# A change to a kernel

A Trainium2 kernel in raw Bass. Each change is traced through the code before it is run; then its result is given, and at the end why.

## The inputs

From the reference program:

~~~python
D_MODEL = 1024
BATCH = 1
SEQ = 256
DEPTH = 4
N_MIXERS = 3
MEM_LEN = 256
BLOCK = 128
ROPE_THETA = 10000.0
NEG = -1e30
LN_EPS = 1e-5
RMS_EPS = 1e-6
A_HEADS = 16
A_KV_HEADS = 4
A_HEAD_DIM = 64
A_WINDOW = 128
LRU_WIDTH = D_MODEL
LRU_BLOCKS = 4
LRU_BLOCK_W = LRU_WIDTH // LRU_BLOCKS
LRU_CONV = 4
LRU_C = 8.0
C_HEADS = 8
C_NOPE = 128
C_ROPE = 64
C_V = 128
C_Q_RANK = 384
C_KV_RANK = 256
X_HEADS = 4
X_HEAD_DIM = D_MODEL // X_HEADS
D_FF = 2816
FFN_CONV = 3
ALPHA = (2.0 * DEPTH) ** 0.25
BETA = (8.0 * DEPTH) ** -0.25
N_A = (DEPTH + 2) // 3
N_B = (DEPTH + 1) // 3
N_C = DEPTH // 3
DEPTH_2 = 2
HEAD_DIM = 64
N_HEADS_TOTAL = D_MODEL // HEAD_DIM
N_MEM_HEADS = 4
N_MIX_HEADS = N_HEADS_TOTAL - N_MEM_HEADS
D_MIX = N_MIX_HEADS * HEAD_DIM
D_MEMQ = N_MEM_HEADS * HEAD_DIM
MEM_TOKENS = 256
CONV_WIDTH = 3
Q_BLOCK = 128
DILATED_BRANCHES = ((128, 1), (512, 4), (2048, 16))
N_MIXERS_2 = 2
N_A_LAYERS = (DEPTH_2 + 1) // 2
N_B_LAYERS = DEPTH_2 // 2
NORM_EPS = 1e-6
def setup_inputs(seed=0):
    out = dict(first_inputs(seed))
    for name, value in second_inputs(seed + 1).items():
        if name != "x":
            out[name + "_2"] = value
    return out
def setup_inputs(seed=0):
    import zlib
    import numpy as np
    out = dict(_drawn_inputs(seed))
    spreads = {}
    factors = {'a_sinks': 4.158,
     'b_conv_b': 6.776,
     'b_b_rgate': 8.0,
     'b_b_igate': 8.0,
     'c_q_norm': 8.0,
     'c_kv_norm': 8.0,
     'f_conv_b': 8.0,
     'norm_mem_2': 4.576,
     'conv_b_2': 2.719}
    for name, (base, spread) in spreads.items():
        noise = np.random.default_rng([zlib.crc32(name.encode()), seed]).standard_normal(out[name].shape)
        drawn = base * np.exp(spread * noise) if base else spread * noise
        out[name] = __import__('jax').numpy.asarray(drawn.astype(out[name].dtype))
    for name, factor in factors.items():
        out[name] = (out[name] * factor).astype(out[name].dtype)
    return out
~~~

## The kernel

This version passes the check below. Parts that the changes do not touch are left out, as marked.

~~~python
from contextlib import ExitStack, contextmanager
import concourse.bass as bass
from concourse import mybir
F32 = mybir.dt.float32
F32R = mybir.dt.float32r
ACT = mybir.ActivationFunctionType
ALU = mybir.AluOpType
AX = mybir.AxisListType.X
P = 128
SEQ = 256
TB = SEQ // P
D = 1024
KT = D // P
# ... lines 14 to 19 left out
FT = FF // P
TAPS = 3
A_HEADS, A_KV, HD = 16, 4, 64
C_HEADS, C_NOPE, C_ROPE, C_V, C_QR, C_KVR = 8, 128, 64, 128, 384, 256
X_HEADS, X_HD = 4, 256
LRU_TAPS, LRU_C = 4, 8.0
MIX_HEADS, MEM_HEADS = 12, 4
D_MIX, D_MEMQ = MIX_HEADS * HD, MEM_HEADS * HD
# ... lines 28 to 30 left out
BANK = 512
class Count:
# ... lines 33 to 35 left out
    def up(self, ins):
        ins.then_inc(self.sem, self.by)
        self.n += 1
        return self.now()
    def now(self):
        return (self, self.n, self.prog.loop is not None)
# ... lines 42 to 46 left out
        self.done = Count(prog, name)
# ... lines 48 to 68 left out
class Program:
# ... lines 70 to 91 left out
    def sbuf(self, name, shape, dt=F32):
        return self.ctx.enter_context(self.nc.sbuf_tensor(name, shape, dt))
class Split:
    def __init__(self, prog, name, tiles):
        self.hi = prog.sbuf(name + "_hi", [P, tiles, SEQ], F32R)
        self.lo = prog.sbuf(name + "_lo", [P, tiles, SEQ], F32R)
        self.ready, self.busy = [[]] * tiles, []
class WeightStream:
# ... lines 100 to 102 left out
        self.hi = prog.sbuf("w_hi", [P, RING, UNIT], F32R)
        self.lo = prog.sbuf("w_lo", [P, RING, UNIT], F32R)
# ... lines 105 to 107 left out
        self.used = Count(prog, "w_used")
# ... lines 109 to 118 left out
    def split(self):
# ... lines 120 to 124 left out
        p.act.wait(self.landed[s].at(v // RING + 1), self.used.at(v - RING + 1))
# ... lines 126 to 135 left out
    def take(self, src):
        u, p = self.next, self.prog
        self.next += 1
        s, (_, k, n) = u % RING, src.shape
        p.sp.wait(self.lo_done.at(u - RING + 1))
        self.landed[s].up(p.nc.sync.dma_start(
            self.raw[:, s, 0:k * n].rearrange("p (k n) -> p k n", k=k), src))
        self.catch_up()
        p.pe.wait(self.lo_done.at(u + 1))
        return [t[:, s, 0:k * n].rearrange("p (k n) -> p k n", k=k) for t in (self.hi, self.lo)]
def product(nc, out, stat, mov, first, last):
    nc.tensor.matmul(out, stat[0], mov[0], start=first, stop=False)
    nc.tensor.matmul(out, stat[0], mov[1], start=False, stop=False)
    return nc.tensor.matmul(out, stat[1], mov[0], start=False, stop=last)
def rows(ap, n=P):
    return ap.rearrange("(k p) n -> p k n", p=n)
class Model:
    def __init__(self, nc, ctx, t, total):
# ... lines 154 to 162 left out
        self.psum = ctx.enter_context(nc.psum_tensor("psum", [P, 8, BANK], F32))
        self.bank_free = [[] for _ in range(8)]
        self.turn = 0
        self.x_tok = p.sbuf("x_tok", [P, TB, D])
        self.n_tok = p.sbuf("n_tok", [P, TB, D])
        self.x_ready, self.n_busy = [], []
        self.normed, self.squared, self.factor = [None] * TB, [None] * TB, [None] * TB
        self.xt = Split(p, "xt", KT)
# ... lines 171 to 179 left out
        self.mask = p.sbuf("mask", [P, P + SEQ])
# ... lines 181 to 184 left out
        self.kt = p.sbuf("kt", [P, KT, SEQ])
        self.v = p.sbuf("v", [P, TB, D])
        self.qrt = p.sbuf("qrt", [P, 4, SEQ])
        self.krt = p.sbuf("krt", [P, SEQ])
        self.e = p.sbuf("e", [P, 2, 2, TB * SEQ])
        self.pt = p.sbuf("pt", [P, 2, 2, TB * SEQ])
        self.tok = p.sbuf("tok", [P, TB, D])
        self.tok_busy = []
# ... lines 193 to 201 left out
        for dst, src in ((self.ident[:], t["c_ident"]), (self.rope_cos[:], rows(t["c_cos"])),
                         (self.rope_sin[:], rows(t["c_sin"]))):
            self.load(dst, src, (), self.const_loads)
        self.consts = self.const_loads.now()
    def load(self, dst, src, after=(), count=None):
        if count is None:
            count = self.loads[self.load_turn % len(self.loads)]
            self.load_turn += 1
            self.pool.wait(count.now())
        self.pool.wait(*after)
        with self.nc.allow_non_contiguous_dma(reason="small parameter"):
            ins = self.nc.gpsimd.dma_start(dst, src)
        return count.up(ins)
    def bank(self, wide=False):
        k = self.turn % 8 if wide else 4 + self.turn % 4
        self.turn += 1
        self.pe.wait(*self.bank_free[k])
        return k
    def params(self):
# ... lines 221 to 223 left out
        batches, self.col = [], {}
# ... lines 225 to 234 left out
        batches.append(("lru", [tile(t["b_conv_w"][0]), tile(t["b_conv_b"]), tile(t["b_b_rgate"]),
                                tile(t["b_b_igate"]), tile(t["b_lambda"]), tile(t["c_q_norm"]),
                                tile(t["c_kv_norm"])]))
        total = sum(a.shape[0] for _, parts in batches for a in parts)
# ... lines 239 to 242 left out
        for j, (name, parts) in enumerate(batches):
            if name is not None:
                self.col[name] = at
# ... lines 246 to 251 left out
        self.par_loaded = self.par_loads.now()
    def turn_params(self):
        for src, r, at in self.par_jobs:
            k = self.bank()
            m = self.pe([self.par_loaded, self.consts],
                        lambda e: e.transpose(self.psum[:, k, 0:r], src, self.ident[0:r, 0:r]))
            m = self.act([m], lambda e: e.copy(self.par[:, at:at + r], self.psum[:, k, 0:r]))
            self.bank_free[k] = [m]
        self.par_ready = m
        self.dve.wait(m)
    def cols(self, name, off, n):
        a = self.col[name] + off
        return self.par[:, a:a + n]
    def split_out(self, dst, tiles, src, after=(), scale=None):
        hi, lo = dst.hi[:, tiles, :], dst.lo[:, tiles, :]
        m = self.act([*after, *dst.busy], lambda e: e.copy(hi, src))
        m2 = self.dve([m], lambda e: e.tensor_tensor(lo, src, hi.bitcast(F32), ALU.subtract))
        for j in range(tiles.start, tiles.stop):
            dst.ready[j] = [m2]
        return m2
    def to_features(self, src, ntiles, dst, tile0, after, gain=None, bias=None):
        banks, marks = {}, {}
        for b in range(TB):
            self.pe.wait(self.consts)
            self.pe.wait(after[b])
            for j in range(ntiles):
                if j % 2 == 0 and b == 0:
                    banks[j] = self.bank()
                k = banks[j - j % 2]
                ins = self.nc.tensor.transpose(
                    self.psum[:, k, (j % 2) * SEQ + b * P:(j % 2) * SEQ + (b + 1) * P], src(b, j), self.ident[:])
                if b == TB - 1 and (j % 2 == 1 or j == ntiles - 1):
                    marks[j - j % 2] = self.pe.done.up(ins)
        scaled = None
        for j, m in marks.items():
            k, nt = banks[j], min(2, ntiles - j)
            out = self.psum[:, k, :].rearrange("p (a n) -> p a n", a=2)
            tiles = slice(tile0 + j, tile0 + j + nt)
            if gain is None:
                self.bank_free[k] = [self.split_out(dst, tiles, out[:, 0:nt, :], [m])]
                continue
            f = self.fresh_turn % 2
            self.fresh_turn += 1
            tmp = self.fresh[:, f]
            m1 = self.act([m, *self.fresh_busy[f]], lambda e: e.activation(
                tmp[:, 0, :], out[:, 0, :], ACT.Identity, scale=gain[:, j:j + 1],
                bias=0.0 if bias is None else bias[:, j:j + 1]))
            if nt == 2:
                g = gain[:, j + 1:j + 2]
                if bias is None:
                    m1 = self.dve([m1], lambda e: e.tensor_scalar(tmp[:, 1, :], out[:, 1, :], g, None, ALU.mult))
                else:
                    m1 = self.dve([m1], lambda e: e.tensor_scalar(
                        tmp[:, 1, :], out[:, 1, :], g, bias[:, j + 1:j + 2], ALU.mult, ALU.add))
            self.bank_free[k] = [m1]
            if scaled is not None:
                self.split_scaled(dst, *scaled)
            scaled = (f, tiles, nt, m1)
        if scaled is not None:
            self.split_scaled(dst, *scaled)
    def split_scaled(self, dst, f, tiles, nt, m):
        self.fresh_busy[f] = [self.split_out(dst, tiles, self.fresh[:, f, 0:nt, :], [m])]
    def rsqrt(self, src, col, eps, after):
        r = self.norm[:, col:col + 2]
        m = self.dve(after, lambda e: e.tensor_scalar(r, src, eps, None, ALU.add))
        return self.pool([m, self.half_neg], lambda e: e.tensor_tensor(r, r, self.eps_pow[:], ALU.pow))
    def feature_out(self, out, unit, x, x0=0):
        hi, lo = unit
        n = hi.shape[1]
        for k in range(n):
            self.pe.wait(x.ready[x0 + k])
# ... lines 323 to 331 stand in the diff
                tb = slice(b * P, (b + 1) * P)
                for k in range(kn):
                    self.pe.wait(x.ready[k0 + k])
                    ins = product(self.nc, outs[b], (x.hi[:, k0 + k, tb], x.lo[:, k0 + k, tb]),
                                  (hi[:, k, :], lo[:, k, :]), k0 + k == 0, k0 + k == ktiles - 1)
            k0 += kn
            m = self.w.used.up(ins)
        x.busy = [m]
        return m
    def project_features(self, w, col0, tiles, dst, x, scale=None):
        j0 = 0
        if w.shape[0] == D:
            ks = [self.bank(), self.bank()]
            units = [self.w.take(rows(w)[:, :, col0 + j * P:col0 + (j + 1) * P]) for j in range(2)]
            for k in range(KT):
                self.pe.wait(x.ready[k])
                for (hi, lo), b in zip(units, ks):
                    ins = product(self.nc, self.psum[:, b, 0:SEQ], (hi[:, k, :], lo[:, k, :]),
                                  (x.hi[:, k, :], x.lo[:, k, :]), k == 0, k == KT - 1)
                    if k == KT - 1:
                        m = self.w.used.up(ins)
                        d = dst[:, ks.index(b), :]
                        if scale is None:
                            m1 = self.act([m], lambda e: e.copy(d, self.psum[:, b, 0:SEQ]))
                        else:
                            m1 = self.act([m], lambda e: e.activation(d, self.psum[:, b, 0:SEQ], ACT.Copy,
                                                                      scale=scale))
                        self.bank_free[b] = [m1]
            j0 = 2
        for j in range(j0, tiles, 2):
            nt = min(2, tiles - j)
            k = self.bank()
            out = self.psum[:, k, :].rearrange("p (a n) -> p a n", a=2)
            for a in range(nt):
                c = col0 + (j + a) * P
                unit = self.w.take(rows(w)[:, :, c:c + P])
                m = self.w.used.up(self.feature_out(out[:, a, :], unit, x))
            d = dst[:, j:j + nt, :]
            if scale is None:
                m1 = self.act([m], lambda e: e.copy(d, out[:, 0:nt, :]))
            else:
                m1 = self.act([m], lambda e: e.activation(d, out[:, 0:nt, :], ACT.Copy, scale=scale))
# ... lines 374 to 385 stand in the diff
        for b in range(TB):
            self.pe.wait(*self.bank_free[2 * b])
        m = self.token_out([self.psum[:, 2 * b, :] for b in range(TB)], half(0), x, KT)
        for b in range(TB):
            self.pe.wait(*self.bank_free[2 * b + 1])
        self.w.hold = self.w.next
        for b in range(TB):
            part_done(b, 0, m)
        units = [self.w.take(src) for src in half(1)]
        for b in range(TB):
            tb = slice(b * P, (b + 1) * P)
            for k in range(KT):
                hi, lo = units[k // 2]
                ins = product(self.nc, self.psum[:, 2 * b + 1, :], (x.hi[:, k, tb], x.lo[:, k, tb]),
                              (hi[:, k % 2, :], lo[:, k % 2, :]), k == 0, k == KT - 1)
                if b == TB - 1 and k % 2 == 1:
                    m = self.w.used.up(ins)
            if b < TB - 1:
                m = self.pe.done.up(ins)
# ... lines 405 to 407 left out
    def rope(self, src, heads, b, dst, after):
        src = src.rearrange("p (h d) -> p h d", d=HD)
        cos = self.rope_cos[:, b, :].unsqueeze(1).broadcast_to([P, heads, HD])
        sin = self.rope_sin[:, b, :].unsqueeze(1).broadcast_to([P, heads, HD])
        swap = self.swap[:, 0:heads * HD].rearrange("p (h d) -> p h d", d=HD)
        h = HD // 2
        self.dve(after, lambda e: e.tensor_tensor(dst, src, cos, ALU.mult))
        self.dve(self.swap_busy, lambda e: e.tensor_tensor(swap[:, :, 0:h], src[:, :, h:HD], sin[:, :, 0:h],
                                                           ALU.mult))
        m = self.dve([], lambda e: e.tensor_tensor(swap[:, :, h:HD], src[:, :, 0:h], sin[:, :, h:HD], ALU.mult))
        done = self.dve([m], lambda e: e.tensor_tensor(dst, dst, swap, ALU.add))
        self.swap_busy = [done]
        return m, done
    def turn_half(self, half, ntiles, dst, done):
        m = self.turn_tokens(lambda b, i: self.tok[:, b, half * BANK + i * P:half * BANK + (i + 1) * P],
                             ntiles, dst, [done])
        self.tok_half_busy[half] = self.tok_busy
        return m
    def rotated(self, w, col, n, half, dst, waiting):
        ks, outs, m = self.project_tokens(w, col, n, self.xt)
        for b in range(TB):
            read, done = self.rope(outs[b], n // HD, b, self.tok[:, b, half * BANK:half * BANK + n].rearrange(
                "p (h d) -> p h d", d=HD), [m, *self.tok_half_busy[half]])
            self.bank_free[ks[b]] = [read]
        if waiting is not None:
            self.turn_half(*waiting)
        return (half, n // P, dst, done)
    def turn_tokens(self, src, ntiles, dst, after):
        for j in range(0, ntiles, 2):
            nt = min(2, ntiles - j)
            k = self.bank()
            out = self.psum[:, k, :].rearrange("p (a n) -> p a n", a=2)
            self.pe.wait(*after)
            for a in range(nt):
                for b in range(TB):
                    ins = self.nc.tensor.transpose(out[:, a, b * P:(b + 1) * P], src(b, j + a), self.ident[:])
            m = self.pe.done.up(ins)
            m1 = self.act([m], lambda e: e.copy(dst[:, j:j + nt, :], out[:, 0:nt, :]))
            self.bank_free[k] = [m1]
        self.tok_busy = [m]
        return m1
    def attend(self, groups, per, score, value, dst, ready, scale=1.0, mask=False, row_add=None,
               sink=None):
        nc = self.nc
        if mask:
            self.dve.wait(*self.mask_in)
            keys = [slice(0, P), slice(P, P + SEQ)]
            turned = [(slice(0, SEQ), 0), (slice(SEQ, SEQ + P), P)]
            width = P + SEQ
        else:
            keys = [slice(b * SEQ, (b + 1) * SEQ) for b in range(TB)]
            turned = [(slice(c * SEQ, (c + 1) * SEQ), 0) for c in range(TB)]
            width = TB * SEQ
        self.pe.wait(*ready)
        pt_busy, e_busy = [[], []], [[], []]
        def scores(g):
            banks = []
            for h in groups[g][0]:
                k = self.bank(wide=True)
                banks.append((k, self.pe.done.up(score(h, lambda b: self.psum[:, k, keys[b]]))))
            return banks
        def exponentials(g, banks):
# ... lines 470 to 474 left out
            for i, (h, (k, m)) in enumerate(zip(heads, banks)):
                src = self.psum[:, k, :]
                if mask:
                    e = self.e[:, s, i, :]
                    if row_add is None:
                        m = self.dve([m], lambda v: v.scalar_tensor_tensor(
                            e[:, 0:width], src[:, 0:width], scale, self.mask[:, 0:width],
                            ALU.mult, ALU.add))
                    else:
                        for b in range(TB):
                            m = self.dve([m], lambda v: v.scalar_tensor_tensor(
                                e[:, keys[b]], src[:, keys[b]], row_add(h, b), self.mask[:, keys[b]],
                                ALU.add, ALU.add))
                    self.bank_free[k] = [m]
# ... lines 489 to 496 left out
            if sink is not None:
                h0 = heads[0] * TB
                m = self.dve([m], lambda v: v.tensor_tensor(mx, mx, sink[:, h0:h0 + n], ALU.max))
            nm_done = m = self.dve([m], lambda v: v.tensor_scalar(
                nm, mx, -(1.0 if mask else scale), None, ALU.mult))
            if sink is not None:
# ... lines 503 to 505 left out
            for i, (src, k) in enumerate(sources):
# ... lines 507 to 527 left out
        def normalise(group):
            s, heads, tiles, sm, rs, after, es = group
            if sink is not None:
                after = self.dve([after], lambda v: v.tensor_tensor(sm, sm, es, ALU.add))
# ... lines 532 to 562 left out
        for g in range(n + 2):
# ... lines 564 to 567 left out
            if out is not None:
                k, tiles, m = out
                nt = tiles.stop - tiles.start
                part = self.psum[:, k, 0:nt * SEQ].rearrange("p (a n) -> p a n", a=nt)
# ... lines 572 to 574 left out
    def norm_sink(self, l, k, last=False):
# ... lines 576 to 582 left out
        def part(b, c, mark):
            cs = slice(c * BANK, (c + 1) * BANK)
            z = self.n_tok[:, b, :]
            if b == TB - 1 and c == 1:
                self.norm_apply(0)
                if last:
                    self.last_x(0)
            m = self.dve([mark, *self.x_ready, *self.n_busy], lambda e: e.scalar_tensor_tensor(
                z[:, cs], self.x_tok[:, b, cs], ALPHA, self.psum[:, 2 * b + c, :], ALU.mult, ALU.add))
            self.bank_free[2 * b + c] = [m]
            m = self.dve([m], lambda e: e.bn_stats(stats[:, b, 6 * c:6 * c + 6], z[:, cs]))
            if c == 1:
                m = self.dve([m], lambda e: e.bn_aggr(mv[:, b, :], stats[:, b, :]))
                r = self.norm[:, 4 + b:5 + b]
                m = self.dve([m], lambda e: e.tensor_scalar(r, mv[:, b, 1:2], LN_EPS, None, ALU.add))
                m = self.pool([m, self.half_neg], lambda e: e.tensor_tensor(r, r, self.eps_pow[:, 0:1], ALU.pow))
                self.normed[b] = (m, z, mv[:, b, 0:1], r)
# ... lines 600 to 606 left out
        done = self.normed[1]
# ... lines 608 to 615 left out
        self.n_busy = [m, pe_read]
# ... lines 617 to 635 left out
    def rms_factor(self, b):
        r = self.norm[:, 20 + b:21 + b]
        part = [self.norm[:, 16 + 2 * b + c:17 + 2 * b + c] for c in range(2)]
# ... lines 639 to 645 left out
    def rms(self, src, width, dst, after, col, busy=()):
        before = self.act.done.now()
        squares = self.e[:].rearrange("p a b n -> p (a b n)")
        for b in range(TB):
            m = self.act([*after, before], lambda e: e.activation(
                squares[:, b * D:b * D + width], src(b), ACT.Square,
                accum_out=self.norm[:, col + b:col + b + 1]))
        m = self.dve([m], lambda e: e.tensor_scalar(
            self.norm[:, col:col + 2], self.norm[:, col:col + 2], 1.0 / width, None, ALU.mult))
        r = self.rsqrt(self.norm[:, col:col + 2], col + 2, RMS_EPS, [m])
        for b in range(TB):
            m = self.dve([r, *busy], lambda e: e.tensor_scalar(
                dst(b), src(b), self.norm[:, col + 2 + b:col + 3 + b], None, ALU.mult))
        return m
# ... lines 660 to 669 left out
    def mem_keys_values(self):
# ... lines 671 to 676 left out
        self.tok_busy = [self.pe.done.now()]
        m = self.project_features(t["mem_w_kv"], 0, KT, self.mem_kt, self.xt)
        for c in range(2):
            ks, outs, m = self.project_tokens(t["mem_w_kv"], D + c * BANK, BANK, self.xt)
# ... lines 681 to 684 left out
    def load_mask(self, name):
        src = self.t[name]
        self.mask_in = [self.load(self.mask[:, 0:P], src[0:P, 0:P], [self.dve.done.now()]),
                        self.load(self.mask[:, P:P + SEQ], src[P:SEQ, :])]
    def sliding_attention(self, j, part_done):
# ... lines 690 to 693 left out
        sink = self.qrt[:, 0, 0:A_HEADS * TB]
        self.dve([m], lambda e: e.tensor_copy(
            sink.rearrange("p (h b) -> p h b", b=TB),
            self.small[:, 4, 0:A_HEADS].unsqueeze(2).broadcast_to([P, A_HEADS, TB])))
        kw = A_KV * HD
        ks, outs, m = self.project_tokens(w, 2 * BANK, kw, self.xt)
        for b in range(TB):
            keys = self.tok[:, b, 0:2 * kw].rearrange("p (h c d) -> p h c d", c=2, d=HD)
            read, done = self.rope(outs[b], A_KV, b, keys[:, :, 0, :], [m, *self.tok_busy])
            done = self.dve([done], lambda e: e.tensor_copy(keys[:, :, 1, :], keys[:, :, 0, :]))
            self.bank_free[ks[b]] = [read]
        self.tok_half_busy = [[], self.tok_busy]
        waiting = (0, A_KV, self.kt[:, 0:A_KV, :], done)
        for c in range(2):
            waiting = self.rotated(w, c * BANK, BANK, 1 - c, self.qt[:, 4 * c:4 * c + 4, :], waiting)
        ks, outs, m = self.project_tokens(w, 2 * BANK + kw, kw, self.xt)
        for b in range(TB):
            m1 = self.act([m], lambda e: e.copy(self.v[:, b, 0:kw], outs[b]))
            self.bank_free[ks[b]] = [m1]
        m = self.turn_half(*waiting)
        self.tok_busy = [self.pe.done.now()]
        def score(h, out):
            p0, n = (h % 2) * HD, h // (A_HEADS // A_KV)
            for b in range(TB):
                o = out(b)
                ins = nc.tensor.matmul(o, self.qt[p0:p0 + HD, h // 2, b * P:(b + 1) * P],
                                       self.kt[p0:p0 + HD, n, 0:o.shape[1]], start=True, stop=True)
# ... lines 721 to 724 left out
        self.attend([([2 * g, 2 * g + 1], slice(g, g + 1)) for g in range(A_HEADS // 2)], 2,
                    score, value, self.xt, [m, m1], HD ** -0.5, mask=True, sink=sink)
        self.out_project(t["a_w_o"][j], self.xt, part_done)
    def recurrent_block(self, part_done):
        t, nc = self.t, self.nc
        w, lru = t["b_w_in"][0], lambda off, n=1: self.cols("lru", off, n)
        conv_b, b_r, b_i, lam = (LRU_TAPS * KT + q * KT for q in range(4))
        gate, u = self.qt, self.kt
# ... lines 733 to 735 left out
        lm = lru(lam, KT)
# ... lines 737 to 740 left out
        m = self.dve([m, self.dve.done.now()], lambda e: e.tensor_tensor(sp, sp, pos, ALU.add))
        m = self.dve([m], lambda e: e.tensor_scalar(pos, sp, LRU_C, None, ALU.mult))
        lam_done = self.dve([m], lambda e: e.tensor_scalar(neg, sp, -LRU_C, None, ALU.mult))
        for j in range(2 * KT):
            k = self.bank()
            out = self.psum[:, k, 0:SEQ]
            unit = self.w.take(rows(w)[:, :, j * P:(j + 1) * P])
            m = self.w.used.up(self.feature_out(out, unit, self.xt))
            if j < KT:
                m = self.act([m], lambda e: e.activation(gate[:, j, :], out, ACT.Gelu_apprx_tanh))
            else:
                i = j - KT
                tap = lambda q: lru(q * KT + i)
                m = self.act([m], lambda e: e.activation(u[:, i, :], out, ACT.Identity,
                                                         scale=tap(LRU_TAPS - 1), bias=lru(conv_b + i)))
# ... lines 756 to 759 left out
            self.bank_free[k] = [m]
        self.xt.busy = [self.w.used.now()]
        self.split_out(self.xt, slice(0, KT), u[:], [m])
        th = self.pt[:].rearrange("p a b (c n) -> p (a b c) n", n=SEQ)
        gates = {}
        for half in range(2):
            for name, dst, bias in (("b_w_rgate", r, b_r), ("b_w_igate", ig, b_i)):
                wg = t[name][0].rearrange("h (k p) n -> p (h k) n", p=P)
                hi, lo = self.w.take(wg[:, 4 * half:4 * half + 4, :])
                for blk in range(2):
                    k = self.bank()
                    out = self.psum[:, k, :].rearrange("p (a n) -> p a n", a=2)
                    for a in range(2):
                        for q in range(2):
                            kt = 4 * half + 2 * blk + q
                            self.pe.wait(self.xt.ready[kt])
                            cs = slice(a * P, (a + 1) * P)
                            ins = product(nc, out[:, a, :], (hi[:, 2 * blk + q, cs], lo[:, 2 * blk + q, cs]),
                                          (self.xt.hi[:, kt, :], self.xt.lo[:, kt, :]), q == 0, q == 1)
                    m = self.w.used.up(ins) if blk == 1 else self.pe.done.up(ins)
                    for a in range(2):
                        jt = 4 * half + 2 * blk + a
                        m1 = self.act([m], lambda e: e.activation(dst[:, jt, :], out[:, a, :], ACT.Sigmoid,
                                                                  bias=lru(bias + jt)))
                    self.bank_free[k] = [m1]
            gates[half] = m1
        self.xt.busy = [self.w.used.now()]
# ... lines 787 to 789 left out
        halves = [slice(0, KT // 2), slice(KT // 2, KT)]
# ... lines 791 to 798 left out
        roots = [self.act([m], lambda e: e.activation(th[:, h, :], th[:, h, :], ACT.Sqrt, scale=2.0))
                 for h, m in zip(halves, roots)]
        for h, m in zip(halves, roots):
            m = self.dve([m], lambda e: e.tensor_tensor(th[:, h, :], th[:, h, :], ig[:, h, :], ALU.mult))
            for j in range(h.start, h.stop):
                m1 = self.dve([m, ma], lambda e: e.tensor_tensor_scan(u[:, j, :], r[:, j, :], th[:, j, :], 0.0,
                                                                      ALU.mult, ALU.add))
            for q in range(h.start, h.stop, 2):
                qs = slice(q, q + 2)
                m = self.dve([m1], lambda e: e.tensor_tensor(u[:, qs, :], u[:, qs, :], gate[:, qs, :], ALU.mult))
                self.split_out(self.xt, qs, u[:, qs, :], [m])
        self.out_project(t["b_w_o"][0], self.xt, part_done)
# ... lines 811 to 839 stand in the diff
            kf, k = self.bank(), self.bank()
            flat = self.psum[:, kf, :].rearrange("p (a n) -> p a n", a=2)
            out = self.psum[:, k, :].rearrange("p (b n) -> p b n", b=TB)
            for a in range(2):
                h = 2 * g + a
                hi, lo = self.w.take(wq[:, :, h * hw:(h + 1) * hw])
                self.feature_out(flat[:, a, :], (hi[:, :, 0:C_NOPE], lo[:, :, 0:C_NOPE]), self.xt)
                for b in range(TB):
                    tb = slice(b * P, (b + 1) * P)
                    for q in range(3):
                        ins = product(nc, out[:, b, a * C_ROPE:(a + 1) * C_ROPE],
                                      (self.xt.hi[:, q, tb], self.xt.lo[:, q, tb]),
                                      (hi[:, q, C_NOPE:hw], lo[:, q, C_NOPE:hw]), q == 0, q == 2)
                m = self.w.used.up(ins)
            m1 = self.act([m], lambda e: e.copy(self.qt[:, 2 * g:2 * g + 2, :], flat))
            self.bank_free[kf] = [m1]
            qr = self.tok[:, :, g * P:(g + 1) * P]
            for b in range(TB):
# ... lines 858 to 888 stand in the diff
            for b in range(TB):
                tb = slice(b * P, (b + 1) * P)
                o = out(b)
                n = o.shape[1]
                nc.tensor.matmul(o, self.qt[:, h, tb], self.kt[:, h, 0:n], start=True, stop=False)
                ins = nc.tensor.matmul(o, self.qrt[p0:p0 + C_ROPE, h // 2, tb],
                                       self.krt[p0:p0 + C_ROPE, 0:n], start=False, stop=True)
# ... lines 896 to 902 stand in the diff
        m = self.project_features(t["x_w_q"][l], 0, KT, self.qt, self.xt)
        per_head = X_HD // P
        def score(h, out):
            for b in range(TB):
                for q in range(per_head):
                    ins = nc.tensor.matmul(out(b), self.qt[:, per_head * h + q, b * P:(b + 1) * P],
                                           self.mem_kt[:, per_head * h + q, :],
                                           start=q == 0, stop=q == per_head - 1)
            return ins
        def value(h):
            return [(q, 0, P, (lambda q: lambda c: self.mem_v[:, c, h * X_HD + q * P:h * X_HD + (q + 1) * P])(q))
                    for q in range(per_head)]
        self.attend([([h], slice(per_head * h, per_head * (h + 1))) for h in range(X_HEADS)], 1,
                    score, value, self.xt, [m, self.mem_ready], X_HD ** -0.5)
        self.out_project(t["x_w_o"][l], self.xt, part_done)
    def seed_accumulators(self):
        for k in range(4):
            self.pe.wait(self.zeros_done, *self.bank_free[k])
            self.nc.tensor.matmul(self.psum[:, k, :], self.zeros[:, 0:P], self.zeros[:], start=True,
                                  stop=False, skip_group_check=True)
    def feed_forward(self, up, down, params, silu_half):
        nc, w, psum = self.nc, self.w, self.psum
        up, down = rows(up), rows(down)
        c0 = self.col[params]
        conv, act_out = self.qt, self.kt
        hid = self.hid
# ... lines 929 to 933 left out
        def conv_tile(m, i):
            s = m % 2
            off = (lambda q: slice(c0 + q, c0 + q + 1)) if i is None else \
                  (lambda q: bass.ds(i * 2 + (c0 + q), 1))
            col = (lambda q: self.par[:, off(q)])
            out = psum[:, slot_bank[s], :].rearrange("p (a n) -> p a n", a=2)
            if m < 2:
                self.pe.wait(*self.bank_free[slot_bank[s]])
            else:
                self.pe.wait(V.at(v0 + VT * (m - 2) + 4))
            if m == 0:
                out = [out[:, 0, :], psum[:, banks[1], 0:SEQ]]
                self.pe.wait(*self.bank_free[banks[1]])
                units = [w.take(up[:, :, half * FT * P:half * FT * P + P]) for half in range(2)]
                for k in range(KT):
                    self.pe.wait(self.xt.ready[k])
                    for half, (hi, lo) in enumerate(units):
                        ins = product(nc, out[half], (hi[:, k, :], lo[:, k, :]),
                                      (self.xt.hi[:, k, :], self.xt.lo[:, k, :]), k == 0, k == KT - 1)
                        if k == KT - 1:
                            made = w.used.up(ins)
            else:
                out = [out[:, 0, :], out[:, 1, :]]
                for half in range(2):
                    c = slice((half * FT + m) * P, (half * FT + m + 1) * P) if i is None else \
                        bass.ds(i * (2 * P) + (half * FT + m) * P, P)
                    unit = w.take(up[:, :, c])
                    made = w.used.up(self.feature_out(out[half], unit, self.xt))
# ... lines 962 to 965 left out
            for half in range(2):
                t = half * FT + m
                base = self.act([], lambda e: e.activation(
                    conv[:, 2 * s + half, :], out[half], ACT.Identity,
                    scale=col((TAPS - 1) * 2 * FT + t), bias=col(TAPS * 2 * FT + t)))
            self.dve.wait(base)
            order = (silu_half, 1 - silu_half)
            for d in range(1, TAPS):
                for half in order:
                    t = half * FT + m
                    cv = conv[:, 2 * s + half, :]
                    self.dve([V.at(V.n - 1)] if d > 1 else [], lambda e: e.scalar_tensor_tensor(
                        cv[:, d:SEQ], out[half][:, 0:SEQ - d], col((TAPS - 1 - d) * 2 * FT + t),
                        cv[:, d:SEQ], ALU.mult, ALU.add))
            conv_done = V.now()
# ... lines 981 to 984 left out
            hi, lo = hid.hi[:, s, :], hid.lo[:, s, :]
            mh = self.act([mp, *freed], lambda e: e.copy(hi, prod))
            self.dve([mh], lambda e: e.tensor_tensor(lo, prod, hi.bitcast(F32), ALU.subtract))
        def down_tile(m, i):
            s = m % 2
            rowsel = slice(m, m + 1) if i is None else bass.ds(i * 2 + m, 1)
            hi, lo = w.take(down[:, rowsel, :])
            self.pe.wait(V.at(v0 + VT * (m + 1)))
            for b in range(TB):
                for c in range(2):
                    ins = down_part(s, (hi, lo), b, c, False)
            return w.used.up(ins)
        def down_part(s, unit, b, c, last):
            cs, tb = slice(c * BANK, (c + 1) * BANK), slice(b * P, (b + 1) * P)
            stat = (hid.hi[:, s, tb], hid.lo[:, s, tb])
            for x, y in ((0, 0), (0, 1), (1, 0)):
                ins = nc.tensor.matmul(psum[:, 2 * b + c, :], stat[x], unit[y][:, 0, cs], start=False,
# ... lines 1002 to 1015 left out
        units = [w.take(down[:, m:m + 1, :]) for m in (FT - 2, FT - 1)]
        marks = []
        for b in range(TB):
            for c in range(2):
                for m in (FT - 2, FT - 1):
                    self.pe.wait(V.at(v0 + VT * (m + 1)))
                    ins = down_part(m % 2, units[m - FT + 2], b, c, m == FT - 1)
                    if b == TB - 1 and c == 1:
                        marks.append(w.used.up(ins))
# ... lines 1025 to 1028 left out
        self.xt.busy = [marks[-1][-1]]
# ... lines 1030 to 1035 left out
        self.n_busy = [self.pe.done.now()]
# ... lines 1037 to 1047 left out
    def second_memory_norm(self):
        m = self.load(self.tok[:], rows(self.t["mem_2"]), [*self.tok_busy])
        tok = lambda b: self.tok[:, b, :]
# ... lines 1051 to 1054 left out
        self.tok_busy = [self.pe.done.now()]
    def second_memory(self, l):
        w = self.t["w_mem_kv_2"][l]
        self.project_features(w, 0, D_MEMQ // P, self.mem_kt, self.xt)
        ks, outs, m = self.project_tokens(w, D_MEMQ, D_MEMQ, self.xt)
# ... lines 1060 to 1078 left out
    def values_2(self, w, col0):
        for c, n in ((0, BANK), (BANK, D_MIX - BANK)):
            ks, outs, m = self.project_tokens(w, col0 + c, n, self.xt)
# ... lines 1082 to 1085 left out
    def forgetting_attention(self):
# ... lines 1087 to 1094 left out
        self.project_features(w, 0, tiles, self.qt, self.xt, scale=HD ** -0.5)
        self.project_features(w, D_MIX, tiles, self.kt, self.xt)
        self.values_2(w, 2 * D_MIX)
        ks, outs, m = self.project_tokens(w, 3 * D_MIX, MIX_HEADS, self.xt)
        z, ab, s, w8, neg, lf = (self.small[:, q, :] for q in (0, 1, 2, 3, 5, 6))
        H = MIX_HEADS
        for b in range(TB):
            m = self.dve([m, l1], lambda e: e.tensor_tensor(z[:, b * H:(b + 1) * H], outs[b],
                                                            self.small[:, 4, 0:H], ALU.add))
            self.bank_free[ks[b]] = [m]
        m = self.dve([m], lambda e: e.scalar_tensor_tensor(ab, z, -1.0, z, ALU.mult, ALU.max))
        m1 = self.dve([], lambda e: e.tensor_scalar(neg, z, 0.0, None, ALU.min))
# ... lines 1107 to 1109 left out
        m2 = self.project_features(w, 3 * D_MIX + H, D_MEMQ // P, self.qrt, self.xt)
        k = self.bank()
        self.pe.wait(m, l0, one)
        out = self.psum[:, k, 0:2 * H]
        nc.tensor.matmul(out[:, 0:H], tri, lf[:, 0:H], start=True, stop=True)
        nc.tensor.matmul(out[:, H:2 * H], tri, lf[:, H:2 * H], start=True, stop=False)
        m = self.pe.done.up(nc.tensor.matmul(out[:, H:2 * H], ones, lf[:, 0:H], start=False, stop=True))
        csum = self.norm[:, 8:8 + 2 * H]
        m3 = self.dve([m], lambda e: e.tensor_copy(csum, out))
        neg_c = self.tok[:, :, 0:P]
        mz = self.dve([*self.tok_busy], lambda e: e.memset(neg_c, 0.0))
# ... lines 1121 to 1124 left out
        self.bank_free[k] = [m3]
        m = self.turn_tokens(lambda b, i: neg_c[:, b, :], 1, self.krt[:].unsqueeze(1), [m4])
        def minus_c(h, p0, out):
            return nc.tensor.matmul(out, self.ident[p0:p0 + HD, p0 + h:p0 + h + 1].broadcast_to([HD, P]),
                                    self.krt[p0:p0 + HD, 0:out.shape[1]], start=False, stop=True)
        self.small_attention(MIX_HEADS, self.qt, self.kt, self.v, 0, [m, m2], mask=True, extra=minus_c,
                             row_add=lambda h, b: csum[:, b * H + h:b * H + h + 1])
        self.row_busy = [self.pe.done.now()]
    def dilated_attention(self):
# ... lines 1134 to 1137 left out
        self.tok_half_busy = [self.tok_busy, self.tok_busy]
        for part, dst in ((0, self.qt), (1, self.kt)):
            for c, n in ((0, BANK), (BANK, D_MIX - BANK)):
                waiting = self.rotated(w, part * D_MIX + c, n, half, dst[:, c // P:(c + n) // P, :], waiting)
# ... lines 1142 to 1144 left out
        m = self.project_features(w, 3 * D_MIX, D_MEMQ // P, self.qrt, self.xt)
        self.small_attention(MIX_HEADS, self.qt, self.kt, self.v, 0, [m], scale=HD ** -0.5, mask=True)
    def build(self):
        t, p = self.t, self.p
        self.hid = Split(p, "hid", 2)
        self.mem_keys_values()
        self.turn_params()
        self.to_features(lambda b, j: self.x_tok[:, b, j * P:(j + 1) * P], KT, self.xt, 0, self.x_ready * 2)
        self.x_ready.append(self.pe.done.now())
# ... lines 1154 to 1175 left out
        for l in range(DEPTH_2):
            self.second_memory(l)
            self.norm_to_features(self.cols("norms_2", l * KT, KT))
# ... lines 1179 to 1182 left out
            self.small_attention(MEM_HEADS, self.qrt, self.mem_kt, self.mem_v, D_MIX // P,
# ... lines 1184 to 1186 left out
            self.norm_to_features(self.cols("norms_2", (2 * DEPTH_2 + l) * KT, KT))
# ... lines 1188 to 1198 left out
        for b in range(TB):
            z = self.n_tok[:, b, :]
            m = self.dve([self.normed[b], gain], lambda e: e.tensor_tensor(z, z, self.gain_row[:], ALU.mult))
            self.sp.wait(m)
            self.stores.up(self.nc.sync.dma_start(self.t["out"][b * P:(b + 1) * P, :], z))
        self.sp.wait(self.stores.now())
        self.units = self.w.next
def two_stacks_kernel(nc, tensors, total_units):
    with ExitStack() as ctx:
        t = dict(tensors)
        for name in ("x", "mem", "mem_2", "out"):
            t[name] = t[name].rearrange("a s d -> (a s) d")
        model = Model(nc, ctx, t, total_units)
        model.build()
        return model.units
_INS = ["x", "mem", "a_w_qkv", "a_sinks", "a_w_o", "b_w_in", "b_conv_w", "b_conv_b", "b_w_rgate",
        "b_b_rgate", "b_w_igate", "b_b_igate", "b_lambda", "b_w_o", "c_w_down", "c_q_norm", "c_kv_norm",
        "c_w_uq", "c_w_ukv", "c_w_o", "mem_w_kv", "x_w_q", "x_w_o", "f_w_up", "f_conv_w", "f_conv_b",
# ... lines 1217 to 1223 stand in the diff
    i, j = np.arange(SEQ)[:, None], np.arange(SEQ)[None, :]
    d = i - j
    inv = (f(1.0) / (f(10000.0) ** (np.arange(0, HD, 2, dtype=f) / f(HD)))).astype(f)
    ang = np.arange(SEQ, dtype=f)[:, None] * inv[None, :]
    cos, sin = np.cos(ang).astype(f), np.sin(ang).astype(f)
    neg = f(-1e30)
    count = ((d >= 0) & (d <= 128)).astype(int) + ((d >= 0) & (d % 4 == 0)) + ((d >= 0) & (d % 16 == 0))
    return {
        "c_ident": np.eye(P, dtype=f),
        "c_triangle": np.triu(np.ones((P, P), dtype=f)),
        "c_cos": np.concatenate([cos, cos], 1),
# ... lines 1235 to 1239 left out
def kernel(**inputs):
# ... lines 1241 to 1252 left out
    two_stacks_kernel(nc, tensors, UNITS)
    r = _run(nc, [arrays], core_ids=[0])
    return r.results[0]["out_0_dram"]
~~~

## The check

Each version is built for the chip and then run in the instruction-level simulator with its race detector on. The run must end, and the outputs must be finite and agree with the reference within bounds. A version can fail by a data race, a semaphore race, a deadlock, NaN or inf, wrong values, a read of memory that it has not written, or a refusal by the build. The simulator fills memory that was never written with NaN and refuses most reads of bytes that still belong to an earlier tile.

## Change 1, to the kernel above

~~~diff
--- before.py
+++ after.py
@@ -323,9 +323,11 @@
             ins = product(self.nc, out, (hi[:, k, :], lo[:, k, :]),
                           (x.hi[:, x0 + k, :], x.lo[:, x0 + k, :]), k == 0, k == n - 1)
         return ins
-    def token_out(self, outs, units, x, ktiles):
+    def token_out(self, outs, units, x, ktiles, between=None):
         k0 = 0
-        for src in units:
+        for u, src in enumerate(units):
+            if between is not None and u == between[0]:
+                between[1]()
             hi, lo = self.w.take(src)
             kn = hi.shape[1]
             for b in range(TB):
@@ -374,12 +376,12 @@
             self.bank_free[k] = [m1]
         x.busy = [m]
         return m1
-    def project_tokens(self, w, col0, n, x):
+    def project_tokens(self, w, col0, n, x, between=None):
         kn = 2 if n > 256 else 4 if n > P else KT
         ks = [self.bank() for _ in range(TB)]
         outs = [self.psum[:, k, 0:n] for k in ks]
         units = [rows(w)[:, j:j + kn, col0:col0 + n] for j in range(0, KT, kn)]
-        m = self.token_out(outs, units, x, KT)
+        m = self.token_out(outs, units, x, KT, between)
         return ks, outs, m
     def out_project(self, w, x, part_done):
         half = lambda c: [rows(w)[:, j:j + 2, c * BANK:(c + 1) * BANK] for j in range(0, KT, 2)]
@@ -811,29 +813,56 @@
     def latent_attention(self, part_done):
         t, nc = self.t, self.nc
         self.load_mask("c_mask_causal")
-        w = rows(t["c_w_down"][0])
-        width = C_QR + C_KVR + C_ROPE
-        for col, n in ((0, 512), (512, width - 512)):
-            ks, outs, m = self.project_tokens(t["c_w_down"][0], col, n, self.xt)
-            for b in range(TB):
-                m1 = self.act([m, *self.tok_busy], lambda e: e.copy(self.tok[:, b, col:col + n], outs[b]))
-                self.bank_free[ks[b]] = [m1]
-        self.tok_busy = []
+        c_kv = C_KVR + C_ROPE
+        ks, outs, m = self.project_tokens(t["c_w_down"][0], C_QR, c_kv, self.xt)
+        for b in range(TB):
+            kv_in = self.act([m, *self.tok_busy], lambda e: e.copy(self.tok[:, b, C_QR:C_QR + c_kv], outs[b]))
+            self.bank_free[ks[b]] = [kv_in]
         off = LRU_TAPS * KT + 4 * KT
         lat = lambda c0, n: (lambda b: self.tok[:, b, c0:c0 + n])
         dst = lambda c0, n: (lambda b: self.n_tok[:, b, c0:c0 + n])
-        m = self.rms(lat(0, C_QR), C_QR, dst(0, C_QR), [m1], 8, self.n_busy)
-        m = self.rms(lat(C_QR, C_KVR), C_KVR, dst(C_QR, C_KVR), [m1], 12)
-        self.to_features(lambda b, j: self.n_tok[:, b, j * P:(j + 1) * P], 3, self.xt, 0, [m, m],
-                         self.cols("lru", off, 3))
-        self.to_features(lambda b, j: self.n_tok[:, b, C_QR + j * P:C_QR + (j + 1) * P], 2, self.xt, 3, [m, m],
-                         self.cols("lru", off + 3, 2))
-        self.n_busy = [*self.n_busy, self.pe.done.now()]
+        kv_normed = self.rms(lat(C_QR, C_KVR), C_KVR, dst(C_QR, C_KVR), [kv_in], 12, self.n_busy)
         kr = self.tok[:, :, 768:896].rearrange("p b (c d) -> p b c d", c=2)
         for b in range(TB):
-            _, done = self.rope(self.tok[:, b, C_QR + C_KVR:width], 1, b, kr[:, b, 0:1, :], [m1])
+            _, done = self.rope(self.tok[:, b, C_QR + C_KVR:C_QR + c_kv], 1, b, kr[:, b, 0:1, :], [kv_in])
             done = self.dve([done], lambda e: e.tensor_copy(kr[:, b, 1, :], kr[:, b, 0, :]))
-        self.turn_tokens(lambda b, i: self.tok[:, b, 768:896], 1, self.krt[:].unsqueeze(1), [done])
+        def turn_latent():
+            self.to_features(lambda b, j: self.n_tok[:, b, C_QR + j * P:C_QR + (j + 1) * P], 2, self.hid, 0,
+                             [kv_normed] * 2, self.cols("lru", off + 3, 2))
+            self.turn_tokens(lambda b, i: self.tok[:, b, 768:896], 1, self.krt[:].unsqueeze(1), [done])
+        ks, outs, m = self.project_tokens(t["c_w_down"][0], 0, C_QR, self.xt, (3, turn_latent))
+        for b in range(TB):
+            q_in = self.act([m, *self.tok_busy], lambda e: e.copy(self.tok[:, b, 0:C_QR], outs[b]))
+            self.bank_free[ks[b]] = [q_in]
+        q_normed = self.rms(lat(0, C_QR), C_QR, dst(0, C_QR), [q_in], 8)
+        kvw = C_NOPE + C_V
+        wkv = rows(t["c_w_ukv"][0])
+        for g in range(C_HEADS // 2):
+            if g == C_HEADS // 2 - 1:
+                self.to_features(lambda b, j: self.n_tok[:, b, j * P:(j + 1) * P], 3, self.xt, 0,
+                                 [q_normed] * 2, self.cols("lru", off, 3))
+                self.n_busy = [*self.n_busy, self.pe.done.now()]
+            hi, lo = self.w.take(wkv[:, :, g * 2 * kvw:(g + 1) * 2 * kvw])
+            k = self.bank()
+            out = self.psum[:, k, :].rearrange("p (a n) -> p a n", a=2)
+            for a in range(2):
+                cs = slice(a * kvw, a * kvw + C_NOPE)
+                ins = self.feature_out(out[:, a, :], (hi[:, :, cs], lo[:, :, cs]), self.hid)
+            m = self.pe.done.up(ins)
+            m1 = self.act([m], lambda e: e.copy(self.kt[:, 2 * g:2 * g + 2, :], out))
+            self.bank_free[k] = [m1]
+            k = self.bank()
+            out = self.psum[:, k, :].rearrange("p (b n) -> p b n", b=TB)
+            part = lambda a, q: a[:, q, :].rearrange("p (h d) -> p h d", h=2)[:, :, C_NOPE:kvw]
+            for b in range(TB):
+                tb = slice(b * P, (b + 1) * P)
+                for q in range(2):
+                    ins = product(nc, out[:, b, :].rearrange("p (h d) -> p h d", h=2),
+                                  (self.hid.hi[:, q, tb], self.hid.lo[:, q, tb]),
+                                  (part(hi, q), part(lo, q)), q == 0, q == 1)
+            m = self.w.used.up(ins)
+            v_done = self.act([m], lambda e: e.copy(self.v[:, :, g * 2 * C_V:(g + 1) * 2 * C_V], out))
+            self.bank_free[k] = [v_done]
         hw = C_NOPE + C_ROPE
         wq = rows(t["c_w_uq"][0])
         for g in range(C_HEADS // 2):
@@ -858,31 +887,7 @@
                 read, done = self.rope(out[:, b, 0:P], 2, b, qr[:, b, :].rearrange("p (h d) -> p h d", h=2),
                                        [m])
             self.bank_free[k] = [read]
-        self.turn_tokens(lambda b, i: self.tok[:, b, i * P:(i + 1) * P], C_HEADS // 2, self.qrt, [done])
-        kvw = C_NOPE + C_V
-        wkv = rows(t["c_w_ukv"][0])
-        for g in range(C_HEADS // 2):
-            hi, lo = self.w.take(wkv[:, :, g * 2 * kvw:(g + 1) * 2 * kvw])
-            k = self.bank()
-            out = self.psum[:, k, :].rearrange("p (a n) -> p a n", a=2)
-            for a in range(2):
-                cs = slice(a * kvw, a * kvw + C_NOPE)
-                ins = self.feature_out(out[:, a, :], (hi[:, :, cs], lo[:, :, cs]), self.xt, 3)
-            m = self.pe.done.up(ins)
-            m1 = self.act([m], lambda e: e.copy(self.kt[:, 2 * g:2 * g + 2, :], out))
-            self.bank_free[k] = [m1]
-            k = self.bank()
-            out = self.psum[:, k, :].rearrange("p (b n) -> p b n", b=TB)
-            part = lambda a, q: a[:, q, :].rearrange("p (h d) -> p h d", h=2)[:, :, C_NOPE:kvw]
-            for b in range(TB):
-                tb = slice(b * P, (b + 1) * P)
-                for q in range(2):
-                    ins = product(nc, out[:, b, :].rearrange("p (h d) -> p h d", h=2),
-                                  (self.xt.hi[:, 3 + q, tb], self.xt.lo[:, 3 + q, tb]),
-                                  (part(hi, q), part(lo, q)), q == 0, q == 1)
-            m = self.w.used.up(ins)
-            m1 = self.act([m], lambda e: e.copy(self.v[:, :, g * 2 * C_V:(g + 1) * 2 * C_V], out))
-            self.bank_free[k] = [m1]
+        m1 = self.turn_tokens(lambda b, i: self.tok[:, b, i * P:(i + 1) * P], C_HEADS // 2, self.qrt, [done])
         self.xt.busy = [m]
         def score(h, out):
             p0 = (h % 2) * C_ROPE
@@ -896,7 +901,7 @@
             return ins
         self.attend([([2 * g, 2 * g + 1], slice(2 * g, 2 * g + 2)) for g in range(C_HEADS // 2)], 2, score,
                     lambda h: [(h % 2, 0, C_V, lambda c: self.v[:, c, h * C_V:(h + 1) * C_V])],
-                    self.xt, [m1], (C_NOPE + C_ROPE) ** -0.5, mask=True)
+                    self.xt, [m1, v_done], (C_NOPE + C_ROPE) ** -0.5, mask=True)
         self.out_project(t["c_w_o"][0], self.xt, part_done)
     def cross_attention(self, l, part_done):
         t, nc = self.t, self.nc
@@ -1217,7 +1222,7 @@
         "f_w_down", "ln_g", "ln_b", "mem_2", "norm_mix_2", "norm_mem_2", "norm_ffn_2", "w_in_fox_2",
         "b_forget_2", "w_in_dil_2", "w_mem_kv_2", "w_out_2", "w_up_2", "conv_w_2", "conv_b_2",
         "w_down_2", "norm_final_2"]
-UNITS = 635
+UNITS = 637
 def shape_constants():
     import numpy as np
     f = np.float32
~~~

### Trace

1. Hunks in order.
 - `token_out`: new `between`, called before a chosen unit is taken.
 - `project_tokens`: passes `between` through.
 - `latent_attention` front: c_w_down is split as 320 columns (kv plus rope), then 384 (q). Touches `tok`, `n_tok`, `norm` columns 8..15, `e`, `hid` instead of `xt` tiles 3..4, `krt`, and PSUM banks 4..7. The c_w_ukv loop moves ahead of c_w_uq, with the q transposes placed at g == 3.
 - After the c_w_uq loop: the old ukv loop goes, and `m1` is now the result of `turn_tokens`.
 - `attend`: ready list becomes `[m1, v_done]`.
 - `UNITS`: 635 to 637.

2. Unit count. `kn = 2 if n > 256 else 4 if n > P else KT`. Before: n = 512 gives 4 units and n = 704 - 512 = 192 gives 2, so 6. After: n = 320 gives 4 and n = 384 gives 4, so 8. The other takes in the block stay at 4 for ukv and 4 for uq. The difference is +2, and 637 matches. The largest new unit is 2 * 384 = 768 elements, below the 2 * 512 already taken from the ring.

3. Banks during the callback. `bank()` gives `4 + self.turn % 4`. Let kv take turns T and T+1, and q take T+2 and T+3; both q groups are open when `turn_latent` runs at u == 3. There `to_features` with 2 tiles takes one bank (j = 0 only), T+4, and `turn_tokens` takes T+5. These are the kv banks, whose `bank_free` is `[kv_in]`. Does either land in an open q bank and clear its written-bits? No: T+4 and T+5 differ from T+2 and T+3 modulo 4. The Trainium skill's PSUM page confines a first matmul's clearing to its own bank, so the q sums survive. The next `bank()`, T+6, is q's first bank, and `bank_free[ks[b]] = [q_in]` was set before that call.

4. Could the PE wait inside the callback close a cycle? PE waits there for `kv_normed` and `done`. These come from Act, Pool and DVE instructions written before the q project, and on PE they depend only on products and transposes already queued. Besides the kv copies' wait on the project's last `used` mark, Act waits on `used` in `split`; splits emitted by the takes of q units 0..2 precede the callback's Act work. The `catch_up` body is left out. The visible bound is `self.used.at(v - RING + 1)`, and each earlier q unit has done `self.w.used.up(ins)` before the callback. The ukv copies of `kt` sit between a take and its `used.up`, and their mark comes from `pe.done` on an earlier product, so they do not need that later increment. No cycle appears in the printed lines.

5. Closure values. `turn_latent` reads `done`, which the uq loop later rebinds. The callback is called inside the q `project_tokens`, while `done` still names the second `kr` copy. `kv_normed`, `off` and `kr` are bound by then too.

6. `tok`. kv copies write 384:704 after `*self.tok_busy`. Rope reads 640:704 after `kv_in` and writes 768:896, also after the wait on old PE readers through Act. `turn_tokens` in the callback sets the new `tok_busy`, so q's copy waits on the PE transpose of `kr`, which is already queued; this is merely stricter. q writes 0:384, disjoint from 384:704 and 768:896. The uq rope writes 0:512: Act's squares of those columns were awaited by DVE in `rms`, while the DVE reads in `rms` are covered by the rope's wait on PE's mark `m`, since PE waited for `kv_normed` and `q_normed` before it. Columns 768:896 remain untouched.

7. `n_tok` and `rms`. The kv `rms` carries `self.n_busy`; the q `rms` has no busy list. Could q overwrite 0:384 under an old reader? DVE has already waited for `n_busy` before the kv write, and its queue is FIFO by the Trainium skill's PSUM page section on engine instructions. The kv transposes read 384:640 while q writes 0:384, so these do not overlap. `e` is rewritten by q's squares: `before = self.act.done.now()` orders them after kv's. The `norm` columns are 12..15 for kv and 8..11 for q. Afterwards `n_busy` gains `self.pe.done.now()` taken behind both transpose sets.

8. `hid`, the new destination. Allocation is `Split(p, "hid", 2)`, so tiles 0 and 1 fit slice(0, 2). `hid.busy` starts empty and no printed line fills it; feed_forward reads `hid` on PE directly. Can Act overwrite those reads? The hi copy waits on `m1`, produced from `fresh`, whose scaling waited on the transpose mark of PE. That mark follows all previous layers' down products on PE, and matmuls complete in program order per the TensorE page of the Trainium skill. The lo write waits on the hi copy. So the old reads are finished.

9. `hid` readers. `feature_out(..., self.hid)` waits `x.ready[0]` and `x.ready[1]`, set by `split_out` to the DVE lo mark, which itself follows the Act hi mark. The v products come later on PE without their own wait, and use those same tiles. The next feed_forward writes `hid` only after conv results from PE products that come after the latent reads. Both directions have an order.

10. `xt`. Both projects set `x.busy = [m]`; the last is q's final unit. The q transposes at g == 3 split into tiles 0..2 after `*dst.busy`, so the c_w_down reads are closed. `ready[0..2]` is renewed, and uq's `feature_out` waits on it. Its second product uses q = 0..2 after that on PE. `self.xt.busy = [m]` now takes uq's last `used` mark, the true final reader, since ukv reads `hid`.

11. ukv trips. g = 0: banks T+6 and T+7, columns 0:512, `kt` tiles 0:2, `v` columns 0:256. g = 2: tiles 4:6. g = 3: `to_features` takes two banks for 3 tiles (j = 0 and 2), then the unit is taken, `kt` tiles 6:8 and `v` 768:1024 are written. Each Act copy waits on its PE mark, and `bank_free` gets that copy. The v output view and stationary slices keep their shapes; only the Split and the tile base 3 to 0 change.

12. Readiness for attend. The earlier `m1` was an Act mark of the v copy. The new `m1` is the Act mark of the last `qrt` copy, after every `qt`, `kt`, `krt` and `v` copy on Act; `v_done` is listed too. The `qrt` transposes wait on the last rope's `done`. All four operand sets are therefore complete before the scores. Whether `fresh` shares bytes with another buffer stands in left-out lines and is not used for the verdict.

13. Weighing. The riskiest new access is the write of `hid` with an empty `busy`, closed by the `fresh` scaling's dependence on a PE mark behind the older reads; the second is the interleaved transposes, closed by the four-bank rotation. Counts, shapes and marks agree. The forecast is that the check passes.

Verdict before the run: it passes the check (chance of passing: 86 in 100).

### Result

The version passed the check.

## Why change 1 passed

A near version deadlocked:

~~~text
DeadlockException: Deadlock detected!
simulate(): machine quiescent with 17 timeline(s) still parked — deadlock:
  core 0 I-16765: parked on SemWait { wait: SyncWait { sync_type: semaphore, id: 112, ant_name: Some("w_lo_done"), wait_mode: sem_ge_imm, wait_value: Some(636), wait_reg: None }, receive_overhead_ns: 12 }
  core 0 I-16795: parked on SemWait { wait: SyncWait { sync_type: semaphore, id: 100, ant_name: Some("pe_done"), wait_mode: sem_ge_imm, wait_value: Some(380), wait_reg: None }, receive_overhead_ns: 7 }
[cut]
~~~

From that version to this one:

~~~diff
--- before.py
+++ after.py
@@ -1223,5 +1223,5 @@
         "b_forget_2", "w_in_dil_2", "w_mem_kv_2", "w_out_2", "w_up_2", "conv_w_2", "conv_b_2",
         "w_down_2", "norm_final_2"]
-UNITS = 635
+UNITS = 637
 def shape_constants():
     import numpy as np
~~~

The easiest place to break was the split of c_w_down. `token_out` takes one weight unit per entry, with `kn = 2 if n > 256 else 4 if n > P else KT`. Before, n = 512 gave 4 units and n = 192 gave 2, making 6. Now n = 320 gives 4 and n = 384 gives 4, making 8. The other takes in the block keep their number, so the total rises by 2, and `UNITS = 637` follows.

The near version differs only in keeping 635. Its message shows a wait on `w_lo_done` for 636. That is `p.pe.wait(self.lo_done.at(u + 1))` at u = 635, the first unit beyond the old total. Likely the splitting in left-out lines stops at the total it was given, so the increment to 636 never comes. The wait on `pe_done` for 380 is likely downstream; the printed part does not say which engine waits there.

The deciding rule rests on the one-line repair, because the lines that use the total are left out: the total handed to `Model` must not fall below the number of units taken, those taken in a loop's body counted for every trip. The message with 635 and the pass with 637 bear it out; a total that is too large was not run.

Elsewhere, four-bank rotation keeps the callback off the two open q sums, and the `fresh` scaling waits on a PE mark behind old `hid` reads. The pass shows this for the simulator; a chip was not run.

The trace in hindsight. Step 2 decided it: 6 units become 8, so 635 + 2 = 637. Its aside "4 for uq" is false: the uq loop calls `self.w.take` inside `for a in range(2)` over 4 groups, which is 8 takes; they are unchanged, so the difference of 2 stands. Step 2 did not follow a wrong total to the wait on `lo_done`, which the near version's message shows.

Step 4 rested partly on the left-out `catch_up`, and step 9 on the left-out waits before the conv tile's Act reads. The pass settles both doubts for the simulator, as well as the empty `hid.busy` of step 8.

To carry over. When a change to this kernel splits a `project_tokens` projection differently, recount the `take` calls through the `kn` rule and compare the difference with the change in `UNITS`; a total left too small ends in a PE wait on `lo_done` that nothing meets.
